# A change to a kernel

A Trainium2 kernel in raw Bass. Each change is traced through the code before it is run; then its result is given, and at the end why.

## The inputs

From the reference program:

~~~python
D_MODEL = 1024
BATCH = 1
SEQ = 512
DEPTH = 1
N_MIXERS = 2
N_ATTN_LAYERS = (DEPTH + N_MIXERS - 1) // N_MIXERS
N_FOURIER_LAYERS = DEPTH // N_MIXERS
N_DIFF_HEADS = 8
DIFF_HEAD_DIM = D_MODEL // N_DIFF_HEADS // 2
DIFF_V_DIM = 2 * DIFF_HEAD_DIM
Q_BLOCK = 128
N_FOURIER_GROUPS = 4
FOURIER_GROUP_DIM = D_MODEL // N_FOURIER_GROUPS
N_EXPERT_GROUPS = 4
EXPERTS_PER_GROUP = 4
N_EXPERTS = N_EXPERT_GROUPS * EXPERTS_PER_GROUP
EXPERT_TOP_K = 2
D_EXPERT = D_MODEL // 2
N_ADA = 6
ADA_INIT_SCALE = 0.5
EPS = 1e-6
DEPTH_2 = 2
N_ATTN_HEADS = 8
HEAD_DIM = D_MODEL // 16
ATTN_DIM = N_ATTN_HEADS * HEAD_DIM
FORGET_BIAS_MEAN = 3.0
POOL_WINDOWS = (2, 4, 8, 16)
N_POOL_GROUPS = len(POOL_WINDOWS)
POOL_GROUP_DIM = D_MODEL // 8
POOL_DIM = N_POOL_GROUPS * POOL_GROUP_DIM
EVEN_IN_DIM = 3 * ATTN_DIM + N_ATTN_HEADS + POOL_DIM
EVEN_MIX_DIM = ATTN_DIM + POOL_DIM
CONV_DIM = D_MODEL
CONV_WIDTH = 31
D_FF = 2816
FFN_CONV_WIDTH = 3
N_EVEN = (DEPTH_2 + 1) // 2
def setup_inputs(seed=0):
    out = dict(first_inputs(seed))
    for name, value in second_inputs(seed + 1).items():
        if name != "x":
            out[name + "_2"] = value
    return out
def setup_inputs(seed=0):
    import zlib
    import numpy as np
    out = dict(_drawn_inputs(seed))
    spreads = {}
    factors = {'norm_mix': 5.969,
     'norm_ffn': 4.306,
     'attn_lam_q1': 200.0,
     'attn_lam_k1': 53.16,
     'attn_lam_q2': 8.0,
     'attn_lam_k2': 8.0,
     'attn_subln': 6.316,
     'router_group_b': 8.0,
     'router_expert_b': 8.0,
     'even_q_norm_g_2': 6.118,
     'even_k_norm_g_2': 4.964,
     'odd_dw_b_2': 3.254,
     'odd_ln_b_2': 6.627,
     'ffn_conv_b_2': 3.172}
    for name, (base, spread) in spreads.items():
        noise = np.random.default_rng([zlib.crc32(name.encode()), seed]).standard_normal(out[name].shape)
        drawn = base * np.exp(spread * noise) if base else spread * noise
        out[name] = __import__('jax').numpy.asarray(drawn.astype(out[name].dtype))
    for name, factor in factors.items():
        out[name] = (out[name] * factor).astype(out[name].dtype)
    return out
~~~

## The kernel

This version passes the check below. Parts that the changes do not touch are left out, as marked.

~~~python
from contextlib import ExitStack
import concourse.bass as bass
from concourse import mybir
F32 = mybir.dt.float32
F32R = mybir.dt.float32r
I32 = mybir.dt.int32
U32 = mybir.dt.uint32
ALU = mybir.AluOpType
ACT = mybir.ActivationFunctionType
AX = mybir.AxisListType
P = 128
T = 512
NT = T // P
D = 1024
KC = D // P
H = 8
# ... lines 17 to 19 left out
FE = 512
FEC = FE // P
FF = 2816
FC = FF // P
WIN = (2, 4, 8, 16)
TAPS = 31
SLOTS = 4
AHEAD = 2
RING = 12
PARTS_M = 6
# ... lines 30 to 41 left out
LAST_FIRST = [KC - 1, KC - 2] + list(range(KC - 2))
# ... lines 43 to 82 left out
class Stream:
    def __init__(self, sem, name, src, raw, hi, lo, loaded=None, before=0):
        self.src, self.raw, self.hi, self.lo = src, raw, hi, lo
        self.loaded = [sem(f"{name}_loaded{s}") for s in range(SLOTS)] if loaded is None else loaded
        self.before = before
        self.hi_done = sem(f"{name}_hi_done")
        self.lo_done = sem(f"{name}_lo_done")
        self.used = sem(f"{name}_used")
    def load(self, sp, i, c, src_i=None):
        s = c % SLOTS
        j = i if src_i is None else src_i
        src = self.src[j:j + 1, s] if isinstance(j, int) else self.src[bass.ds(j, 1), s]
        sp.wait_ge(self.lo_done, i * SLOTS + (c + 1))
        sp.dma_start(self.raw[:, s, :], src).then_inc(self.loaded[s], 16)
    def split_hi(self, act, i, c):
        s = c % SLOTS
        act.wait_ge(self.loaded[s], i * 16 + (self.before + 16 * (c // SLOTS + 1)))
        act.wait_ge(self.used, i * SLOTS + (c + 1))
        act.activation(self.hi[:, s, :], self.raw[:, s, :], ACT.Copy).then_inc(self.hi_done, 1)
    def split_lo(self, dve, i, c):
        s = c % SLOTS
        dve.wait_ge(self.hi_done, i * SLOTS + (c + 1))
        dve.tensor_tensor(self.lo[:, s, :], self.raw[:, s, :], self.hi[:, s, :].bitcast(F32),
                          ALU.subtract).then_inc(self.lo_done, 1)
    def ready(self, pe, i, c):
        pe.wait_ge(self.lo_done, i * SLOTS + (SLOTS + c + 1))
    def multiplied(self, eng, i, c):
        eng.wait_ge(self.used, i * SLOTS + (SLOTS + c + 1))
    def parts(self, c, k, n=P):
        s = c % SLOTS
        return self.hi[:, s, k * n:(k + 1) * n], self.lo[:, s, k * n:(k + 1) * n]
class ExpertStream:
    def __init__(self, sem, src, ring, hi, lo, loaded):
        self.src, self.ring, self.hi, self.lo = src, ring, hi, lo
# ... lines 117 to 119 left out
        self.used = sem("m_used")
    def load(self, sp, base, i, c):
        sp.wait_ge(self.lo_done, base + (c + 1))
        src = self.src[i:i + 1, c] if isinstance(i, int) else self.src[bass.ds(i, 1), c]
        sp.dma_start(self.ring[:, c], src).then_inc(self.loaded[c][0], 16)
    def split_hi(self, act, base, lap, c):
        loaded, before = self.loaded[c % RING]
        act.wait_ge(loaded, lap * 16 + (before + 16 * (c // RING + 1)))
        act.wait_ge(self.used, base + (c + 1))
        act.activation(self.hi[c % PARTS_M], self.ring[:, c % RING], ACT.Copy).then_inc(self.hi_done, 1)
    def split_lo(self, dve, base, c):
        dve.wait_ge(self.hi_done, base + (c + 1))
        dve.tensor_tensor(self.lo[c % PARTS_M], self.ring[:, c % RING], self.hi[c % PARTS_M].bitcast(F32),
                          ALU.subtract).then_inc(self.lo_done, 1)
    def ready(self, pe, base, c):
        pe.wait_ge(self.lo_done, base + (RING + c + 1))
    def multiplied(self, eng, base, c):
        eng.wait_ge(self.used, base + (PARTS_M + c + 1))
    def parts(self, c, k, n):
        return self.hi[c % PARTS_M][:, k * n:(k + 1) * n], self.lo[c % PARTS_M][:, k * n:(k + 1) * n]
def build(nc, a, out):
    ctx = ExitStack()
    with ctx:
# ... lines 143 to 149 left out
        with ExitStack() as st:
            h_hi = sb("h_hi", [P, KC, T], F32R, stack=st)
            h_lo = sb("h_lo", [P, KC, T], F32R, stack=st)
# ... lines 153 to 156 left out
        with ExitStack() as st:
            tmp = sb("tmp", [P, 4, T], stack=st)
# ... lines 159 to 169 left out
        gain_e = sb("gain_e", [P, KC])
# ... lines 171 to 173 left out
        std, rstd = junk[:, 0], junk[:, 1]
# ... lines 175 to 192 left out
        o_ssq, o_std, o_r = o_roots[:, 0], o_roots[:, 1], o_roots[:, 2]
# ... lines 194 to 206 left out
        with ExitStack() as st:
            a_hi = sb("a_hi", [P, KC, T], F32R, stack=st)
            a_lo = sb("a_lo", [P, KC, T], F32R, stack=st)
            v2 = sb("v2", [P, NT, T], stack=st)
# ... lines 211 to 215 left out
            wf_hi = sb("wf_hi", [P, KC, H], F32R, stack=st)
            wf_lo = sb("wf_lo", [P, KC, H], F32R, stack=st)
            nck = sb("nck", [P, 4, T], stack=st)
            qk2 = sb("qk2", [P, 2, 2, T], stack=st)
            sq2 = sb("sq2", [P, 2, T], stack=st)
            negc = sb("negc", [P, T], stack=st)
            r_kept = const[:, CONST["before"].start:CONST["before"].start + T]
            sel = const[:, CONST["before"].start:CONST["dist"].stop].rearrange("p (h c) -> p h c", h=H)
            pt2 = sb("pt2", [P, 2, NT, P], stack=st)
# ... lines 225 to 230 stand in the diff
        with ExitStack() as st:
            with ExitStack() as st2:
                act_out = sb("act_out", [P, KC, T], stack=st2)
            blocks = act_out[:].rearrange("p k (n c) -> p (k n) c", c=32)
            c_lo = sb("c_lo", [P, KC, T], F32R, stack=st)
# ... lines 236 to 244 left out
        with ExitStack() as st:
# ... lines 246 to 252 left out
            rms_t = e_x0[:, 0:4 * P].rearrange("p (n c) -> p n c", n=4)
            gain_sq = e_x0[:, 4 * P:4 * P + 32 * KC].rearrange("p (k c) -> p k c", k=KC)
# ... lines 255 to 270 left out
            gates = sb("gates", [P, 2, NT], stack=st)
# ... lines 272 to 295 left out
        ps = ctx.enter_context(nc.psum_tensor("ps", [P, 8, T], F32))
        SSQ, RB, FIRST = 7, 6, 4
# ... lines 298 to 313 left out
        R_AT = 2 * P
# ... lines 315 to 320 left out
        def C(name, i=0, w=None):
            s = CONST[name]
            return const[:, s] if w is None else const[:, s.start + i:s.start + i + w]
        def PR(name, i=0, w=None):
            s = PARAM[name]
            return param[:, s] if w is None else param[:, s.start + i:s.start + i + w]
# ... lines 327 to 336 left out
        sb_ = Stream(sem, "b", a["w_b"], raw, w_hi, w_lo, in_late, 16 * KC)
        fetched = [sem(f"fetched{s}") for s in range(2)]
        sm = ExpertStream(sem, a["w_m"], ring, [w_hi[:, s] for s in range(SLOTS)] + [m_hi[:, s] for s in range(PARTS_M - SLOTS)],
# ... lines 340 to 345 left out
        x_new, sq_done, sq_free = sems("x_new sq_done sq_free")
        std_done, rstd_done, rms_step, rb_done = sems("std_done rstd_done rms_step rb_done")
# ... lines 348 to 353 left out
        o_std_done, o_r_done, o_scaled, o_tr = sems("o_std_done o_r_done o_scaled o_tr")
        h_turned, h_tok_done, shift_done, h_stored, router_mm = sems("h_turned h_tok_done shift_done h_stored router_mm")
        wr_step, bias_mm, gain_diag_done, shift_in, std_split = sems("wr_step bias_mm gain_diag_done shift_in std_split")
        route, route_sel, route_exp, rounds_done = sems("route route_sel route_exp rounds_done")
# ... lines 358 to 364 left out
        y_evicted, scattered, y_free, y_added, y_turned = sems("y_evicted scattered y_free y_added y_turned")
        y_loaded = in_ada
        late_step, late_hi_done, late_lo_done = lam_step, std_split, route_sel
        out_sem = sem("out_sem")
        w2_in, b_sq, b_ms, b_ln, b_rt, qk_new = sems("w2_in b_sq b_ms b_ln b_rt qk_new")
# ... lines 370 to 375 stand in the diff
        c_stored, c_spread = in_c, y_loaded
        win_step, mix_step, mixed_done, pool_mm = sems("win_step mix_step mixed_done pool_mm")
        g_ck, g_nck, g_s, g_free, g_nm, g_exp, g_r, g_p = sems(
            "g_ck g_nck g_s g_free g_nm g_exp g_r g_p")
        g_tr, g_pt, g_o, g_hi, g_lo = sems("g_tr g_pt g_o g_hi g_lo")
# ... lines 381 to 389 left out
        def shifted_rows(p, g, first, sets):
            n = SHIFTS * (sets - 1) + T
            rows = glu[32 * g:32 * (g + 1), p, first:first + n]
# ... lines 393 to 395 left out
        def _(sp):
# ... lines 397 to 475 left out
            sp.wait_ge(x_new, 5 * KC)
            sp.dma_start(taps_w[:], a["taps_w"]).then_inc(taps_in, 16)
            def shift_rows_of(q, p, first, sets, groups=GROUPS):
                sp.wait_ge(glu_done, q + 3)
                for g in range(groups):
                    sp.dma_start(*shifted_rows(p, g, first, sets)).then_inc(shifted_in[p], 16)
# ... lines 482 to 496 left out
            for n, m in enumerate(LAST_FIRST):
                sp.wait_ge(x_new, 6 * KC + n + 1)
# ... lines 499 to 501 left out
        def _(act):
            norm = [0]
            def rms_square(n, j, k, ready=None, src=x, sem=x_new):
                if j == 0:
                    sqrt_table()
                if ready is not None:
                    act.wait_ge(sem, ready + j + 1)
# ... lines 509 to 518 stand in the diff
                for j, k in enumerate(order):
                    rms_square(n, j, k, ready, src, sem)
            def gained_hi(k, f, ready):
                act.wait_ge(x_new, ready + k + 1)
                act.activation(h_hi[:, k], x[:, k], ACT.Copy, scale=PR("ffn_norm", f * KC + k, 1)).then_inc(hhi_done, 1)
            def split_and_square(stream, i, c0, blocks, n, ready, done=0, behind=None, gain=None):
                for c in range(KC + 1):
                    if done <= c < blocks:
                        stream.split_hi(act, i, c0 + c + AHEAD)
                    if c:
                        if gain is not None:
                            gained_hi(c - 1, gain, ready)
                        rms_square(n, c - 1, c - 1, ready)
                    if behind is not None and c in behind:
                        behind[c]()
            def rms_std(n):
                act.wait_ge(sq_free, 4 + KC * (n + 1))
                act.activation(std, ps[:, sum_bank(n), 0:P], ACT.Sqrt, bias=C("eps"), scale=1.0 / D).then_inc(std_done, 1)
            def hi_parts(at, bias=None, after={}):
                for k in range(KC):
                    act.wait_ge(t_done, at + k + 1)
                    if bias is None:
                        ins = act.activation(h_hi[:, k], tmp[:, k % 4], ACT.Copy)
                    else:
                        ins = act.activation(h_hi[:, k], tmp[:, k % 4], ACT.Identity, bias=bias(k))
                    ins.then_inc(hhi_done, 1)
                    if k in after:
                        sb_.split_hi(act, 0, after[k])
# ... lines 547 to 552 left out
            for k in range(KC):
                if k == KC // 2:
                    act.wait_ge(in_x1, 16)
                act.wait_ge(sq_free, k + 1)
                act.activation(tmp[:, k % 4], x[:, k], ACT.Square).then_inc(sq_done, 1)
# ... lines 558 to 560 left out
            for k in range(KC):
                act.wait_ge(t_done, k + 1)
                act.activation(h_hi[:, k], tmp[:, k % 4], ACT.Identity, bias=mod[:, k:k + 1]).then_inc(hhi_done, 1)
                sa.split_hi(act, 0, k + 1)
            def stage_bias(h):
                if h >= 2:
                    act.wait_ge(s_free, NT * (h - 1))
                act.activation(hd_bias[:, h % 2], C("dist"), ACT.Copy, scale=C("slope", h, 1)).then_inc(hd_ready, 1)
# ... lines 569 to 671 left out
            for t in range(NT):
                act.wait_ge(h_turned, t + 1)
                act.activation(h_tok[:, t].rearrange("p (b c) -> p b c", b=2), ps[:, turned_at(t):turned_at(t) + 2], ACT.Copy,
                               scale=r_tok[:, t:t + 1]).then_inc(h_tok_done, 1)
# ... lines 676 to 691 left out
            def evict_y(base, c, n, s, bank=5):
                sm.multiplied(act, base, c)
                act.wait_ge(y_free, n + 1)
                act.activation(e_y[s][:].rearrange("p (b c) -> p b c", b=2), ps[:, bank:bank + 2], ACT.Copy).then_inc(y_evicted, 1)
            def expert_act(r, e, s):
# ... lines 697 to 711 left out
                if last:
                    act.wait_ge(y_evicted, n + 1)
                    act.activation(late_hi[0], e_y[0][:], ACT.Copy).then_inc(late_hi_done, 1)
            with act.Fori(0, n_rounds) as r:
                base, lap = r * (12 * NE), r * NE
                act.wait_ge(late_hi_done, r + NT)
                for c in range(AHEAD_M):
                    sm.split_hi(act, base, lap, c)
                    if c == 1:
                        act.wait_ge(first_turned, r + 2)
                        act.activation(e0_hi[:, 0:KC // 2].rearrange("p k c -> p (k c)"), ps[:, FIRST], ACT.Copy).then_inc(first_hi, 1)
                act.wait_ge(e_turned, r * NE + 3)
                act.activation(e0_hi[:, KC // 2:].rearrange("p k c -> p (k c)"), ps[:, FIRST + 1], ACT.Copy).then_inc(e_hi_done, 1)
                for c in range(8):
                    sm.split_hi(act, base, lap, c + AHEAD_M)
# ... lines 727 to 735 left out
            act.activation(late_hi[1], e_y[1][:], ACT.Copy).then_inc(late_hi_done, 1)
            sqrt_table()
            sb_.split_hi(act, 0, 0)
            squares_of_both(KC)
            act.wait_ge(rms_step, 2)
            act.activation(std, rms_t[:, 0], ACT.Sqrt, bias=C("eps2"), scale=1.0 / D).then_inc(std_done, 1)
            act.activation(rms_t[:, 1], ps[:, SSQ, 0:P], ACT.Sqrt, bias=C("eps"), scale=1.0 / D).then_inc(std_done, 1)
# ... lines 743 to 757 stand in the diff
                sb_.multiplied(act, 0, (K2 if key else Q2) + 3 * i)
                if i:
                    act.wait_ge(qk_new, 2 * i + key - 1)
                act.activation(sq2[:, key], ps[:, bank], ACT.Square).then_inc(b_sq, 1)
            def ln_qk(i, key):
                act.wait_ge(b_ms, 2 * i + key + 1)
                bank = SSQ if i else 2 + key
                act.activation(sq2[:, key], ps[:, bank], ACT.Ln, bias=C("eps")).then_inc(b_ln, 1)
            def exp_qk(i, key):
                act.wait_ge(b_ln, 2 * i + key + 1)
                act.activation(sq2[:, key], sq2[:, key], ACT.Exp, scale=-0.5).then_inc(b_rt, 1)
            def evict_u(i):
                sb_.multiplied(act, 0, U2 + 3 * i)
                act.activation(u2[:, i, 16:], ps[:, 1], ACT.Copy).then_inc(u2_done, 1)
            def pooled_hi(g):
                act.wait_ge(pool_mm, g + 1)
                act.activation(a_hi[:, NG + g], ps[:, SSQ], ACT.Copy, scale=PR("pool_scale", g, 1)).then_inc(hhi_done, 1)
            def first_neg_c():
                act.wait_ge(g_ck, 1)
                act.activation(nck[:, 0], ps[:, 0], ACT.Copy).then_inc(g_nck, 1)
            def g_exps(g):
                n = (head_step(g)[2] + 1) * P
                act.wait_ge(g_nm, g + 1)
                act.activation(tmp[:, g % 4, 0:n], tmp[:, g % 4, 0:n], ACT.Exp, bias=at_nm[:, g % 2, 0:1],
# ... lines 782 to 789 left out
            def g_out_hi(both):
                i, q = both // NT, both % NT
                act.wait_ge(g_o, both + 1)
                act.activation(a_hi[:, i, q * P:(q + 1) * P], ps[:, RB, 0:P], ACT.Copy).then_inc(g_hi, 1)
            act.wait_ge(f_step, 2)
            act.activation(fl[:, 2], fl[:, 1], ACT.Exp, scale=-1.0).then_inc(f_exp, 1)
# ... lines 796 to 845 left out
            def ffn_act(f, n, t_at, i0, c0):
                rms_std(n)
                sb_.split_hi(act, i0, c0 + AHEAD)
                def up(it, first):
                    for c in range(SLOTS):
# ... lines 851 to 855 left out
                        act.activation(tmp[:, c], ps[:, c], ACT.Identity,
                                       scale=PR_at("ffn_w", it, 6, 3 * p + (f * 2 + val) * 3 * FC + 2),
# ... lines 858 to 879 left out
            def conv_act(it, first, last=False):
                for c in range(SLOTS):
                    if first and c == 1:
                        sb_.split_hi(act, 22, 2 + c + AHEAD)
                    if c % 2:
# ... lines 885 to 894 left out
                        act.activation(part[:, p], glu[:, p, 0:T], ACT.Identity, bias=PR_at("dw_b", it, 2, p),
                                       scale=PR_at("dw_w", it, 2 * TAPS, p * TAPS)).then_inc(prod_done, 1)
                        for j in range(1, POOL_TAPS):
# ... lines 898 to 901 left out
                            act.activation(prod[:, n % 4], glu[:, p, j:j + T], ACT.Copy,
                                           scale=PR_at("dw_w", it, 2 * TAPS, p * TAPS + j)).then_inc(prod_done, 1)
# ... lines 904 to 930 left out
        def _(pe):
            def rms_sum(n, k, src=None):
                pe.wait_ge(sq_done, KC * n + k + 1)
                sum_of(tmp[:, k % 4] if src is None else src[:, k], 0, k == 0, k == KC - 1, bank=sum_bank(n))
            def sum_of(sq, at, first, end, by=None, bank=SSQ, free=True):
                for t in range(NT):
                    last = pe.matmul(ps[32 * t:32 * (t + 1), bank, at:at + P], ones[:, 0:32] if by is None else by, sq[:, t * P:(t + 1) * P],
                                     start=first, stop=end, skip_group_check=True, tile_position=(0, 32 * t))
                if free:
                    last.then_inc(sq_free, 1)
            def rms_three(n, j):
                if j == SUMMED - 1:
                    pe.wait_ge(sq_free, 4 + KC * n + SUMMED)
                    sum_of(squares_of(n), 0, True, False, bank=sum_bank(n), free=False)
                elif j >= SUMMED:
                    pe.wait_ge(sq_done, KC * n + j + 1)
                    sum_of(tmp[:, j % 4], 0, False, j == KC - 1, bank=sum_bank(n))
            def spread(rows, bank, done=rb_done):
                for t in range(NT):
                    last = pe.matmul(ps[:, bank, t * P:(t + 1) * P], C("pick", t * P, P), rows, start=True, stop=True,
                                     skip_group_check=True)
                last.then_inc(done, 1)
            def unread(n, bank=2):
                for _ in range(n):
                    pe.matmul(ps[:, bank], C("ident"), const[:, 0:T], start=True, stop=True, skip_group_check=True)
            def rms_sums(n, src=None, first=0):
                for k in range(first, KC):
                    if k == KC - 1:
                        unread(1)
                    rms_sum(n, k, src)
                unread(2)
                pe.wait_ge(rstd_done, n + 1)
                spread(rstd, RB)
                unread(4)
            def parts_made(k, at):
                pe.wait_ge(hlo_done, at + k + 1)
            def product(dst, w, k, first, last, src_hi=None, src_lo=None):
                hi, lo = w
                a_hi = h_hi[:, k] if src_hi is None else src_hi
                a_lo = h_lo[:, k] if src_lo is None else src_lo
                pe.matmul(dst, hi, a_hi, start=first, stop=False, skip_group_check=True)
                pe.matmul(dst, hi, a_lo, start=False, stop=False, skip_group_check=True)
                return pe.matmul(dst, lo, a_hi, start=False, stop=last, skip_group_check=True)
            def two_products(i, c, banks, at=None, stream=sb_, between=None, src=None):
                stream.ready(pe, i, c + 1)
                for k in range(KC):
                    if between is not None:
                        between(k)
                    if at is not None and at(k) is not None:
                        parts_made(k, at(k))
                    for n in range(2):
                        last = product(ps[:, banks + n], stream.parts(c + n, k), k, k == 0, k == KC - 1,
# ... lines 983 to 994 stand in the diff
            for k in range(KC):
                rms_sum(0, k)
            pe.wait_ge(rstd_done, 1)
            spread(rstd, RB)
            for k in range(KC):
                sa.ready(pe, 0, k)
                parts_made(k, 0)
                if k == 0:
                    pe.wait_ge(rb_copied, 1)
                for b in range(2 * NT):
                    last = product_t(ps[:, b], sa.parts(k, b // NT, T), k, b % NT, k == 0, k == KC - 1)
                    if k == KC - 1 and b < 2 * NT - 1:
                        last.then_inc(v_mm, 1)
                last.then_inc(sa.used, 1)
            def qk_part(c, bank, half):
                if half == 0:
                    sa.ready(pe, 0, c)
                    if c > KC + 2:
                        pe.wait_ge(acc_free, c - KC)
                for k in range(KC // 2 * half, KC // 2 * (half + 1)):
                    last = product(ps[:, bank], sa.parts(c, k), k, k == 0, k == KC - 1)
                if half:
                    last.then_inc(sa.used, 1)
# ... lines 1018 to 1080 left out
            pe.matmul(ps[:, RB, LAM_AT:LAM_AT + 2], ones[0:DH, :], lam_prod[0:DH, :], start=True, stop=True,
                      skip_group_check=True).then_inc(lam_mm, 1)
# ... lines 1083 to 1179 left out
            def slots_of(made):
                pe.wait_ge(onehot_done, made)
                for b in range(2 * NT):
                    last = pe.matmul(ps[:, SSQ, 0:NE * FIELDS], onehot[:, b // NT, b % NT],
                                     tok_table[:, b].rearrange("p e f -> p (e f)"), start=(b == 0), stop=(b == 2 * NT - 1),
                                     skip_group_check=True)
# ... lines 1186 to 1207 left out
            def expert_in(base, c0, bank, second_half=None, src=None, between=None):
                x_hi, x_lo = src or (e_hi, e_lo)
                for b in range(4):
# ... lines 1211 to 1215 left out
                    for j in range(2):
                        hi, lo = sm.parts(c0 + b, j, FE)
# ... lines 1218 to 1228 left out
            def expert_down(base, c0, n, bank=5, src=None, turned_in=None):
# ... lines 1230 to 1233 left out
                for f in range(FEC):
# ... lines 1235 to 1237 left out
                    for half in range(2):
                        hi, lo = sm.parts(c0 + f, half, T)
                        dst = ps[:, bank + half]
# ... lines 1241 to 1243 left out
                    last.then_inc(sm.used, 1)
# ... lines 1245 to 1255 left out
            pe.sem_inc(sm.used, PARTS_M)
# ... lines 1257 to 1276 left out
            pe.wait_ge(sm.used, n_rounds * (12 * NE) + PARTS_M)
            pe.sem_inc(sb_.used, SLOTS)
            pe.wait_ge(y_evicted, n_rounds * NE + 1)
            pe.wait_ge(y_added, NT)
            for k in LAST_FIRST:
                for t in range(NT):
# ... lines 1283 to 1315 stand in the diff
                    last = product(ps[:, bank], sb_.parts(c, k), k, k == 0, k == KC - 1)
                if k1 == KC:
                    last.then_inc(sb_.used, 1)
# ... lines 1319 to 1324 stand in the diff
                        pe.wait_ge(qk_new, 2 * i - 1)
                in_part(Q2 + 3 * i, 3 if i else SSQ, k0, k1)
            def k_part(i, k0, k1):
                if k0 == 0:
                    sb_.ready(pe, 0, K2 + 3 * i)
                    if i:
                        pe.wait_ge(qk_new, 2 * i)
                    else:
                        pe.wait_ge(x_new, 3 * KC)
                in_part(K2 + 3 * i, 5, k0, k1)
            def u_part(i, k0, k1):
                if k0 == 0:
                    sb_.ready(pe, 0, U2 + 3 * i)
                    if i:
                        pe.wait_ge(u2_done, i)
                    else:
                        pe.wait_ge(v2_done, NT)
                in_part(U2 + 3 * i, 1, k0, k1)
            def mean_square(i, key):
# ... lines 1344 to 1350 left out
                bank = SSQ if i else 2 + key
                pe.matmul(ps[:, bank], C("pair"), sq2[:, key], start=True, stop=True, skip_group_check=True).then_inc(b_ms, 1)
# ... lines 1353 to 1358 left out
            def running_sum():
                pe.wait_ge(f_step, 4)
                first = True
                for t in range(NT):
                    for j in range(t + 1):
                        last = pe.matmul(ps[:, RB, (NT + t) * H:(NT + t + 1) * H], C("upto") if j == t else ones[:],
                                         fl[:, 4, j * H:(j + 1) * H], start=first, stop=(j == t), skip_group_check=True)
                        first = False
# ... lines 1367 to 1384 left out
            def g_scores(both):
# ... lines 1386 to 1396 left out
                for j in range(2):
                    pe.matmul(ps[:, 2 * j, q * P:(q + 1) * P], C("ident"), C("causal"), start=False, stop=True,
                              skip_group_check=True).then_inc(g_s, 1)
# ... lines 1400 to 1545 left out
            def taps(it, p, last=False):
# ... lines 1547 to 1552 left out
                for n in range(sets):
                    for g in range(GROUPS):
                        done = pe.matmul(ps[32 * g:32 * (g + 1), 4 + p], blocks[:, at + (g * sets + n)],
                                         shifted[:, p, g, SHIFTS * n:SHIFTS * n + T], start=(n == 0), stop=(n == sets - 1),
                                         skip_group_check=True, tile_position=(0, 32 * g))
# ... lines 1558 to 1597 left out
        def _(dve):
# ... lines 1599 to 1601 left out
            def normalise(h_at, gain, bias=None, after={}):
                def chunk(k):
                    dve.scalar_tensor_tensor(out=tmp[:, k % 4], in0=x[:, k], scalar=gain(k), in1=ps[:, RB],
                                             op0=ALU.mult, op1=ALU.mult).then_inc(t_done, 1)
                def lo(k):
                    dve.wait_ge(hhi_done, h_at + k + 1)
                    if bias is None:
                        ins = dve.tensor_tensor(h_lo[:, k], tmp[:, k % 4], h_hi[:, k].bitcast(F32), ALU.subtract)
                    else:
                        ins = dve.scalar_tensor_tensor(out=h_lo[:, k], in0=tmp[:, k % 4], scalar=bias(k),
                                                       in1=h_hi[:, k].bitcast(F32), op0=ALU.add, op1=ALU.subtract)
                    ins.then_inc(hlo_done, 1)
                chunk(0)
                chunk(1)
                for k in range(KC):
                    lo(k)
                    if k + 2 < KC:
                        chunk(k + 2)
                    if k in after:
                        sb_.split_lo(dve, 0, after[k])
# ... lines 1622 to 1817 left out
                link(dve.tensor_copy(numbers[:, n // 2, n % 2], C("tok")))
            link(dve.tensor_scalar(numbers[:, 1, 1], C("tok"), float(T), None, ALU.add))
            for j in range(LATE):
                link(dve.tensor_scalar(dst_late[:, j:j + 1], C("tok")[:, 0:1], FAR, float(2 * T + j), ALU.mult, ALU.add))
# ... lines 1822 to 1927 left out
            def hidden_lo(n, hi=hid_hi[:], lo=hid_lo[:]):
                dve.wait_ge(hid_hi_done, n + 1)
                dve.tensor_tensor(lo.rearrange("p f c -> p (f c)"), ps[:, 4], hi.bitcast(F32).rearrange("p f c -> p (f c)"),
                                  ALU.subtract).then_inc(hid_lo_done, 1)
# ... lines 1932 to 1938 left out
            def expert_dve(r, e):
# ... lines 1940 to 1942 left out
                for c in range(8, 20):
                    if not last or c + AHEAD_M < 24:
                        sm.split_lo(dve, base, c + AHEAD_M)
# ... lines 1946 to 1959 left out
                slots_wanted()
            dve.sem_inc(hid_done, 1)
            dve.sem_inc(hid_lo_done, 1)
            dve.sem_inc(e_lo_done, 1)
            dve.wait_ge(rounds_done, 1)
# ... lines 1965 to 1970 stand in the diff
                dve.wait_ge(slot_idx, r * 3 + 1)
                dve.scalar_tensor_tensor(out=slot_rows_f[:], in0=over(slot_table[:, :, 2], 1, [P, 2, NE]), scalar=-4096.0,
                                         in1=slot_table[:, :, 0:2].rearrange("p e f -> p f e"), op0=ALU.mult, op1=ALU.add)\
                   .then_inc(slot_idx, 1)
# ... lines 1975 to 1981 stand in the diff
                sm.split_lo(dve, base, 1)
                sm.split_lo(dve, base, 2)
                dve.wait_ge(e_hi_done, r * NE + 1)
                dve.tensor_tensor(e0_lo[:, KC // 2:].rearrange("p k c -> p (k c)"), ps[:, FIRST + 1],
                                  e0_hi[:, KC // 2:].bitcast(F32).rearrange("p k c -> p (k c)"), ALU.subtract).then_inc(e_lo_done, 1)
                sm.split_lo(dve, base, 3)
                for c in range(4, 8 + AHEAD_M):
                    sm.split_lo(dve, base, c)
# ... lines 1990 to 1995 left out
            dve.wait_ge(sm.lo_done, n_rounds * (12 * NE) + RING)
# ... lines 1997 to 2005 left out
            for j in range(LATE):
                dve.tensor_tensor(onehot[:, j], over(token_at[:, j], 2, [P, NT, P]), over(C("iota"), 1, [P, NT, P]),
                                  ALU.is_equal).then_inc(late_lo_done, 1)
            for j in range(LATE):
                dve.wait_ge(late_hi_done, n_rounds + (NT + j))
# ... lines 2011 to 2022 stand in the diff
            dve.tensor_tensor(rms_t[:, 0], ps[:, SSQ, P:2 * P], rms_t[:, 3], ALU.add).then_inc(rms_step, 1)
            dve.wait_ge(std_done, 3)
# ... lines 2025 to 2034 stand in the diff
            for k in range(KC):
                dve.scalar_tensor_tensor(out=x[:, k], in0=x[:, k], scalar=PR("norm_final", k, 1), in1=ps[:, RB - 1],
                                         op0=ALU.mult, op1=ALU.mult).then_inc(x_new, 1)
                if k == KC // 2:
                    sb_.split_lo(dve, 0, Q2 + 1)
# ... lines 2040 to 2044 left out
            dve.tensor_tensor(fl[:, 0].rearrange("p (t h) -> p t h", t=NT),
                              ps[:, RB, 0:NT * H].rearrange("p (t h) -> p t h", t=NT),
                              over(PR("b_f"), 1, [P, NT, H]), ALU.add).then_inc(mix_step, 1)
# ... lines 2048 to 2053 left out
            dve.scalar_tensor_tensor(out=fl[:, 4], in0=fl[:, 0], scalar=0.0, in1=fl[:, 3], op0=ALU.min,
                                     op1=ALU.subtract).then_inc(f_step, 1)
            dve.wait_ge(f_mm, V_MM + 3)
            dve.tensor_copy(cq[:].rearrange("p t h -> p (t h)"), ps[:, RB, NT * H:2 * NT * H]).then_inc(f_step, 1)
            sb_.split_lo(dve, 0, Q2 + 4)
            dve.wait_ge(f_mm, V_MM + 4)
            dve.tensor_scalar(negc[0:H], ps[0:H, RB], -1.0, None, ALU.mult).then_inc(negc_done, 1)
# ... lines 2061 to 2067 left out
            def mix(g):
                w = win[:, g]
                dve.wait_ge(win_step, (g + 1) * (g + 2) // 2)
                dve.tensor_tensor(fix16[:, g % 2], w[:, 16:32], C("invcount", 16 * g, 16), ALU.mult).then_inc(mix_step, 1)
                dve.scalar_tensor_tensor(out=w[:, 32:], in0=w[:, 32:], scalar=1.0 / WIN[g],
                                         in1=u2[:, g, 32:], op0=ALU.mult, op1=ALU.subtract).then_inc(mix_step, 1)
                dve.wait_ge(mix_step, 2 * g + 3)
                dve.tensor_tensor(w[:, 16:32], fix16[:, g % 2], u2[:, g, 16:32], ALU.subtract).then_inc(mixed_done, 1)
# ... lines 2076 to 2216 left out
            def taps_dve(it, p):
# ... lines 2218 to 2221 left out
                for n in range(DVE_TAPS):
# ... lines 2223 to 2229 left out
                    src = part[:, p:p + 1] if on and on not in before else acc
# ... lines 2231 to 2249 left out
            def last_taps():
# ... lines 2251 to 2253 left out
                for n in range(LAST_TAPS):
                    j = TAPS - LAST_TAPS + n
                    src, w, acc = glu[:, p, j:j + T], PR("dw_w", q * TAPS + j, 1), fresh[n % 2]
# ... lines 2257 to 2331 left out
        def _(pool):
# ... lines 2333 to 2411 left out
            def window(g, d):
                n, w = g * (g + 1) // 2 + d, 2 ** d
                src = u2[:, g] if d == 0 else win[:, g] if (g - d) % 2 else win_tmp[:]
# ... lines 2415 to 2567 left out
~~~

## The check

Each version is built for the chip and then run in the instruction-level simulator with its race detector on. The run must end, and the outputs must be finite and agree with the reference within bounds. A version can fail by a data race, a semaphore race, a deadlock, NaN or inf, wrong values, a read of memory that it has not written, or a refusal by the build. The simulator fills memory that was never written with NaN and refuses most reads of bytes that still belong to an earlier tile. The race detector takes semaphore waits and drains, with what follows from them, as order. Queue order serves between TensorE's matmuls and transposes, except in the row-tile case below; on another engine it does not order a compute instruction's write after an earlier compute instruction's read, whatever the distance. It also counts as data races, when nothing orders them, two engines on one PSUM bank and 32-partition quadrant, reads included; two matmuls from different row tiles of one tiling mode into one bank and quadrant; and two Pool instructions in which different Q7 cores both read or both write the same 16 partitions, the cores being counted from each operand's start partition. A wait on an engine's compute instruction covers its earlier compute instructions. Most reads of SBUF or PSUM bytes last written under another tensor's name are refused, padding included.

## Change 1, to the kernel above

~~~diff
--- before.py
+++ after.py
@@ -225,6 +225,7 @@
             fl = sb("fl", [P, 5, NT * H], stack=st)
             cq, fix16 = o_std, o_r.rearrange("p t h -> p (t h)").rearrange("p (n c) -> p n c", n=2)
             gain_q = o_ssq[:, 0, 0:1]
+            r2_tok = o_ssq[:, 1, 0:NT]
         with ExitStack() as st:
             gv_hi = sb("gv_hi", [P, FC, T], F32R, stack=st)
             gv_lo = sb("gv_lo", [P, FC, T], F32R, stack=st)
@@ -370,6 +371,7 @@
         v2_done, zeroed, u2_done = sems("v2_done zeroed u2_done")
         wf_hi_done, f_mm, f_copied = lam_e, v_mm, cond_done
         wf_done = sem("wf_done")
+        plain_hi, plain_lo, r2_mm = o_scaled, o_tr, route_exp
         f_step, f_exp = sems("f_step f_exp")
         negc_done, glu_zero = ones_done, rb_copied
         sel_done = sem("sel_done")
@@ -509,10 +511,23 @@
                 act.wait_ge(sq_free, KC * n + j + 1)
                 act.activation(tmp[:, j % 4], src[:, k], ACT.Square).then_inc(sq_done, 1)
             def squares_of_both(ready):
-                for j, k in enumerate(LAST_FIRST):
-                    act.wait_ge(x_new, ready + j + 1)
-                    act.wait_ge(sq_free, KC * 2 + max(4, 2 * j - 2))
-                    act.activation(tmp[:, j % 4], x[:, k], ACT.Square).then_inc(sq_done, 1)
+                def plain(k):
+                    act.wait_ge(x_new, ready + k + 1)
+                    act.activation(a_hi[:, k], x[:, k], ACT.Copy, scale=gain_e[:, k:k + 1]).then_inc(plain_hi, 1)
+                def square(k):
+                    act.wait_ge(sq_free, KC * 2 + max(4, 2 * k - 2))
+                    act.activation(tmp[:, k % 4], x[:, k], ACT.Square).then_inc(sq_done, 1)
+                for k in range(KC // 2):
+                    plain(k)
+                    square(k)
+                for k in range(KC // 2, KC):
+                    plain(k)
+                act.wait_ge(y_turned, KC)
+                sb_.split_hi(act, 0, 1)
+                for k in range(KC // 2, KC):
+                    square(k)
+                sb_.split_hi(act, 0, 2)
+                sb_.split_hi(act, 0, 3)
             def sqrt_table():
                 act.activation(scrap[:, 0:1], ones[:, 0:1], ACT.Sqrt)
             def rms_squares(n, ready=None, src=x, order=range(KC), sem=x_new):
@@ -743,15 +758,15 @@
             act.sem_inc(sq_done, KC)
             act.wait_ge(w2_in, 32)
             act.activation(wf_hi[:], w_f[:], ACT.Copy).then_inc(wf_hi_done, 1)
-            sb_.split_hi(act, 0, 1)
-            hi_parts(2 * KC, after={2: 2, 5: 3})
+            hi_parts(2 * KC)
             for c in range(Q2, Q2 + 3):
                 sb_.split_hi(act, 0, c)
+            act.wait_ge(rms_step, 3)
+            sb_.multiplied(act, 0, SLOTS - 1)
+            for t in range(NT):
+                act.activation(v2[:, t], ps[:, t], ACT.Copy, scale=r2_tok[:, t:t + 1]).then_inc(v2_done, 1)
             act.wait_ge(f_mm, V_MM + 1)
             act.activation(negc[0:H], ps[0:H, 4], ACT.Copy).then_inc(f_copied, 1)
-            sb_.multiplied(act, 0, SLOTS - 1)
-            for t in range(NT):
-                act.activation(v2[:, t], ps[:, t], ACT.Copy).then_inc(v2_done, 1)
             sb_.split_hi(act, 0, Q2 + 3)
             def square_qk(i, key):
                 bank = 5 if key else 3 if i else SSQ
@@ -983,12 +998,13 @@
                                        *(() if src is None else (src[0][:, k], src[1][:, k])))
                         if k == KC - 1:
                             last.then_inc(stream.used, 1)
-            def product_t(dst, w, k, t, first, last):
+            def product_t(dst, w, k, t, first, last, src=None):
                 hi, lo = w
+                x_hi, x_lo = src or (h_hi, h_lo)
                 tok = slice(t * P, (t + 1) * P)
-                pe.matmul(dst, h_hi[:, k, tok], hi, start=first, stop=False, skip_group_check=True)
-                pe.matmul(dst, h_lo[:, k, tok], hi, start=False, stop=False, skip_group_check=True)
-                return pe.matmul(dst, h_hi[:, k, tok], lo, start=False, stop=last, skip_group_check=True)
+                pe.matmul(dst, x_hi[:, k, tok], hi, start=first, stop=False, skip_group_check=True)
+                pe.matmul(dst, x_lo[:, k, tok], hi, start=False, stop=False, skip_group_check=True)
+                return pe.matmul(dst, x_hi[:, k, tok], lo, start=False, stop=last, skip_group_check=True)
             pe.sem_inc(sa.used, SLOTS)
             pe.sem_inc(sq_free, 4)
             pe.wait_ge(ones_done, 1)
@@ -1283,33 +1299,43 @@
                     pe.matmul(ps[:, k, t * P:(t + 1) * P], y_tok[:, 0, t, k * P:(k + 1) * P], C("ident"), start=(t == 0),
                               stop=False, is_transpose=True, skip_group_check=True)
             pe.wait_ge(late_lo_done, 3 + 2 * LATE)
-            for k in LAST_FIRST:
+            for k in range(KC):
                 for j in range(LATE):
                     for part in (late_hi, late_lo):
                         last = pe.matmul(ps[:, k], part[j][:, k * P:(k + 1) * P], onehot[:, j].rearrange("p t c -> p (t c)"),
                                          start=False, stop=(j == LATE - 1 and part is late_lo), skip_group_check=True)
                 last.then_inc(y_turned, 1)
-            pe.wait_ge(x_new, KC + 2)
-            for j, k in enumerate(LAST_FIRST):
-                pe.wait_ge(sq_done, 2 * KC + j + 1)
-                sum_of(tmp[:, j % 4], 0, j == 0, j == KC - 1)
-                sum_of(tmp[:, j % 4], P, False, j == KC - 1, gain_sq[:, k])
-            unread(2)
-            pe.wait_ge(rstd_done, 3)
-            spread(rstd, RB)
-            unread(2)
-            pe.wait_ge(wf_done, 1)
+            def sums_of_both(first):
+                for k in range(first, first + KC // 2):
+                    pe.wait_ge(sq_done, 2 * KC + k + 1)
+                    sum_of(tmp[:, k % 4], 0, k == 0, k == KC - 1)
+                    sum_of(tmp[:, k % 4], P, False, k == KC - 1, gain_sq[:, k])
             for c in range(SLOTS):
                 sb_.ready(pe, 0, c)
                 for k in (2 * c, 2 * c + 1):
-                    parts_made(k, 2 * KC)
+                    pe.wait_ge(plain_lo, H + k + 1)
                     for t in range(NT):
-                        last = product_t(ps[:, t], sb_.parts(c, k % 2, T), k, t, k == 0, k == KC - 1)
-                    gates = product(ps[0:H, 4], (wf_hi[:, k], wf_lo[:, k]), k, k == 0, k == KC - 1)
-                last.then_inc(sb_.used, 1)
-                if c == 0:
-                    pe.wait_ge(rstd_done, 4)
-                    spread(rms_t[:, 2], RB - 1)
+                        if k == 0:
+                            pe.wait_ge(x_new, KC + t + 1)
+                        last = product_t(ps[:, t], sb_.parts(c, k % 2, T), k, t, k == 0, k == KC - 1, (a_hi, a_lo))
+                    if k % 2:
+                        last.then_inc(sb_.used, 1)
+                    if k < 2:
+                        pe.wait_ge(x_new, 2 * KC)
+                        sums_of_both(k * (KC // 2))
+                    if k == 2:
+                        pe.wait_ge(std_done, 3)
+                        pe.matmul(ps[:, SSQ, R_AT:R_AT + NT], std, C("pick").rearrange("p (t c) -> p t c", t=NT)[:, :, 0], start=True,
+                                  stop=True, skip_group_check=True).then_inc(r2_mm, 1)
+                    if k == 3:
+                        pe.wait_ge(rstd_done, 3)
+                        spread(rstd, RB)
+                        pe.wait_ge(rstd_done, 4)
+                        spread(rms_t[:, 2], RB - 1)
+            pe.wait_ge(wf_done, 1)
+            for k in range(KC):
+                parts_made(k, 2 * KC)
+                gates = product(ps[0:H, 4], (wf_hi[:, k], wf_lo[:, k]), k, k == 0, k == KC - 1)
             gates.then_inc(f_mm, 1)
             def in_part(c, bank, k0, k1):
                 for k in range(k0, k1):
@@ -1319,6 +1345,8 @@
             def q_part(i, k0, k1):
                 if k0 == 0:
                     sb_.ready(pe, 0, Q2 + 3 * i)
+                    if i == 0:
+                        pe.wait_ge(rms_step, 3)
                     if i == 1:
                         pe.wait_ge(b_ln, 2)
                     elif i:
@@ -1965,6 +1993,7 @@
             n_rounds = dve.value_load(rounds[0:1, 0:1], min_val=1, max_val=NT)
             with dve.Fori(0, n_rounds) as r:
                 base = r * (12 * NE)
+                sm.split_lo(dve, base, 0)
                 dve.wait_ge(slots_done, r + 1)
                 dve.wait_ge(idx_ready, r * COPIES + 1)
                 dve.tensor_copy(slot_table[:].rearrange("p e f -> p (e f)"), ps[:, SSQ, 0:NE * FIELDS]).then_inc(slot_idx, 1)
@@ -1975,7 +2004,6 @@
                 dve.wait_ge(slot_idx, r * 3 + 2)
                 dve.tensor_scalar(slot_rows[:], slot_rows_f[:], 4096.0, None, ALU.add).then_inc(slot_idx, 1)
                 dve.tensor_tensor(slot_gate[:], slot_table[:, :, 3], slot_table[:, :, 4], ALU.add)
-                sm.split_lo(dve, base, 0)
                 dve.wait_ge(first_hi, r + 2)
                 dve.tensor_tensor(e0_lo[:, 0:KC // 2].rearrange("p k c -> p (k c)"), ps[:, FIRST],
                                   e0_hi[:, 0:KC // 2].bitcast(F32).rearrange("p k c -> p (k c)"), ALU.subtract).then_inc(first_lo, 1)
@@ -2011,12 +2039,28 @@
                 dve.tensor_tensor(late_lo[j], e_y[j][:], late_hi[j].bitcast(F32), ALU.subtract).then_inc(late_lo_done, 1)
             gain = over(PR("norm_final"), 2, [P, KC, 32])
             dve.tensor_tensor(gain_sq, gain, gain, ALU.mult)
-            for n, k in enumerate(LAST_FIRST):
-                dve.wait_ge(y_turned, n + 1)
+            dve.tensor_tensor(gain_e[:], PR("norm_final"), PR("even_norm"), ALU.mult)
+            sb_.split_lo(dve, 0, 0)
+            def updated(k):
+                dve.wait_ge(y_turned, k + 1)
                 dve.scalar_tensor_tensor(out=x[:, k], in0=ps[:, k], scalar=mod[:, 5 * KC + k:5 * KC + k + 1],
                                          in1=x[:, k], op0=ALU.mult, op1=ALU.add).then_inc(x_new, 1)
-            sb_.split_lo(dve, 0, 0)
-            dve.tensor_tensor(gain_e[:], PR("norm_final"), PR("even_norm"), ALU.mult)
+            def plain(k):
+                dve.wait_ge(plain_hi, H + k + 1)
+                dve.scalar_tensor_tensor(out=a_lo[:, k], in0=x[:, k], scalar=gain_e[:, k:k + 1], in1=a_hi[:, k].bitcast(F32),
+                                         op0=ALU.mult, op1=ALU.subtract).then_inc(plain_lo, 1)
+            for n in range(2):
+                updated(2 * n)
+                updated(2 * n + 1)
+                plain(n)
+            for k in range(4, KC):
+                updated(k)
+            for k in range(2, 5):
+                plain(k)
+            sb_.split_lo(dve, 0, 1)
+            for k in range(5, KC):
+                plain(k)
+            sb_.split_lo(dve, 0, 2)
             dve.wait_ge(sq_free, 4 + KC * 4)
             dve.tensor_scalar(rms_t[:, 3], ps[:, SSQ, 0:P], C("eps"), None, ALU.mult).then_inc(rms_step, 1)
             dve.wait_ge(rms_step, 1)
@@ -2025,10 +2069,13 @@
             dve.reciprocal(rstd, std).then_inc(rstd_done, 1)
             dve.wait_ge(std_done, 4)
             dve.reciprocal(rms_t[:, 2], rms_t[:, 1]).then_inc(rstd_done, 1)
+            dve.wait_ge(r2_mm, 2 + 1)
+            dve.reciprocal(r2_tok, ps[:, SSQ, R_AT:R_AT + NT]).then_inc(rms_step, 1)
+            sb_.split_lo(dve, 0, 3)
             dve.wait_ge(wf_hi_done, 1 + 1)
             dve.tensor_tensor(wf_lo[:], w_f[:], wf_hi[:].bitcast(F32), ALU.subtract).then_inc(wf_done, 1)
             dve.wait_ge(rb_done, 3)
-            normalise(2 * KC, lambda k: gain_e[:, k:k + 1], after={2: 1, 5: 2, 7: 3})
+            normalise(2 * KC, lambda k: gain_e[:, k:k + 1])
             sb_.split_lo(dve, 0, Q2)
             dve.tensor_scalar(gain_q[:], PR("q_norm"), DH ** -0.5, None, ALU.mult).then_inc(f_step, 1)
             dve.wait_ge(rb_done, 4)
~~~

### Trace

1. The hunks, in order.
   - `r2_tok = o_ssq[:, 1, 0:NT]`: a new [128, 4] view in `o_roots`.
   - `plain_hi, plain_lo, r2_mm` become second names for `o_scaled`, `o_tr`, `route_exp`.
   - `squares_of_both`: ACT also writes `a_hi[:, k]`, squares in plain order, and issues `sb_.split_hi` 1 to 3 after `y_turned >= KC`.
   - ACT tail: `hi_parts` loses its splits; `v2` is evicted from banks 0 to 3 with scale `r2_tok`, after `rms_step >= 3`, ahead of the `negc` copy.
   - `product_t` gains `src`.
   - PE: late products run in order 0 to 7. V products read `a_hi`/`a_lo`. Sums into SSQ (bank 7) sit inside k = 0 and 1, a new matmul into `ps[:, SSQ, R_AT:R_AT + NT]` at k = 2, the spreads into banks 6 and 5 at k = 3. Gates follow in bank 4.
   - `q_part` waits `rms_step` 3 for i = 0.
   - DVE: `sm.split_lo(dve, base, 0)` moves to the round's head; `updated` and `plain` interleave; a reciprocal writes `r2_tok`; `normalise` loses its splits.

2. Does `sm.split_lo(dve, base, 0)` at the round's head close a cycle? It waits `hi_done >= base + 1`. ACT's round begins with `late_hi_done >= r + NT`, then `sm.split_hi` for c = 0, before it asks for `first_turned`. No printed ACT wait there needs this round's DVE work. `slot_gate` has no increment, but `first_lo` is incremented after it on the same engine. The SP loads and the PE lines before the loop are left out; the printed lines show no cycle.

3. Do the renamed order and `updated` agree? PE finishes bank k in order 0 to 7 and raises `y_turned` to k + 1. `updated(k)` waits for k + 1 and raises `x_new` to KC + k + 1. ACT `plain(k)` waits `x_new >= 8 + k + 1`. `gain_e` is written on DVE before the first `x_new` increment, so that wait covers it too.

4. The square ring. `square(k)` waits `sq_free >= 16 + max(4, 2k - 2)`.
   - k = 0 to 3: 20, the value after two norms and the initial 4.
   - k = 4 reuses `tmp[:, 0]` and waits for 22, reached after both sums of k = 0.
   - k = 7 waits for 28, after both sums of k = 3.
   - After k = 7 the count is 36, which is DVE's `4 + KC * 4`. The counts match.

5. Is there a deadlock through the interleaving?
   - DVE runs `updated` 0, 1, `plain(0)`, `updated` 2, 3, `plain(1)`, `updated` 4 to 7, then `plain` 2 to 4. ACT's `plain` 0 to 3 need `x_new` up to 12 and its first four squares need 20 only.
   - PE at k = 0 needs lo chunk 0 (`lo_done` 5, split before `updated`), `plain_lo` H + 1, and `x_new` up to 16, all reachable.
   - PE then sums k = 0 to 3, which frees squares 4 to 7; at k = 1 it sums those.
   - PE at k = 2 needs `lo_done` 6, from `split_lo` 1, after ACT's `split_hi` 1. That one waits `y_turned >= 8`, already raised.
   - DVE's `split_lo` 3 follows the reciprocal, which needs `r2_mm`, raised at k = 2. No cycle appears.

6. Banks 0 to 3 for V: each first product waits `x_new >= KC + t + 1`, which comes after DVE has read bank t. Banks 4 to 7 are touched only after `x_new >= 2 * KC`.

7. The new matmul at k = 2:
   `pe.wait_ge(std_done, 3)` and then `pe.matmul(ps[:, SSQ, R_AT:R_AT + NT], std, ...)`.
   It writes all 128 partitions of bank 7, columns 256 to 259. Who else uses bank 7 then? On ACT, unchanged:
   `act.activation(std, rms_t[:, 0], ACT.Sqrt, ...).then_inc(std_done, 1)`
   `act.activation(rms_t[:, 1], ps[:, SSQ, 0:P], ACT.Sqrt, ...).then_inc(std_done, 1)`.
   DVE takes `std` at `std_done >= 3` and `rms_t[:, 1]` at `std_done >= 4`. So the value 3 marks the first of the pair, and the second, which reads bank 7, raises 4.

8. Does another wait order PE's write after that ACT read?
   - k = 2 waits `sb_.ready(pe, 0, 1)`, from DVE's `split_lo` 1, which precedes the `rms_step` work.
   - `plain_lo >= H + 3` comes from DVE's `plain(2)`, also earlier.
   - `x_new >= 2 * KC` is earlier still.
   - `rstd_done` 3 and 4 are waited only at k = 3, after this matmul.
   - The matmul itself waits on `std_done` 3 and nothing later.
   In the other direction, ACT waits `rms_step >= 2` and then issues both square roots with no wait on `r2_mm`. The two accesses are unordered both ways.

9. Do disjoint columns excuse it? The Trainium skill's PSUM page states that two engines in one bank and one 32-partition quadrant collide even at disjoint columns, a TensorE write against a ScalarE read included. Here all four quadrants are shared. The removed arrangement wrote nothing to bank 7 between the sums and the second square root, and its later spreads went to banks 6 and 5. By waits alone, DVE's own bank-7 reads are safe: `rms_t[:, 3]` and `rms_t[:, 0]` precede `std`, and the reciprocal follows `r2_mm`.

10. Remaining places.
   - `v2` scale: `rms_step >= 3` comes from the reciprocal into `r2_tok`, which closes that read; `multiplied(SLOTS - 1)` covers all V products.
   - `q_part` i = 0 overwrites bank 7 only after `rms_step` 3, so after the reciprocal read it.
   - `std` is an fp32 SBUF stationary operand and the moving view is strided fp32 in SBUF; both are legal.
   - Which bytes `a_hi` shares with expert buffers, and where `late_lo` lies against `w_lo` slot 0, is decided in left-out lines.

11. Weighing. Waits, counts and banks hold elsewhere in the printed lines. The matmul into `ps[:, SSQ, R_AT:R_AT + NT]` waits for `std_done` 3 while ACT's read of the same bank raises 4. The pair lacks an order on every schedule, so a detector that judges by waits should report it. The forecast is a data race, a PSUM bank conflict.

Verdict before the run: it fails with a data race (chance of passing: 5 in 100).

### Result

The version failed with a data race.

~~~text
PsumBankConflict: PSUM bank conflict (core 0): PE WRITE(ps) and the earlier Activation READ(ps) both use PSUM bank 7, partitions 0-31, and nothing orders them: the earlier instruction is Activation instruction #535 and engine PE is only synchronized with Activation instructions through #534.
Prior Instruction I-1664 : ACT Activation out=[dt.float32@e_x0_set+128:[[1024, 128], [1, 128]]] in=[dt.float32@ps_set+3584:[[4096, 128], [1, 128]], dt.float32@const_set:[[2259, 128], [1, 1]], 0.0009765625, 0] func=ActivationFunctionType.Sqrt  update:S[std_done]++1
Current Instruction I-5399 :  PE Matmult wait:S[std_done]>=3 out=[dt.float32@ps_set+3840:[[4096, 128], [1, 4]]] in=[dt.float32@const_set+3:[[2259, 128], [128, 4]], dt.float32@junk_set:[[256, 128], [1, 128]]] start_tensor_calc=True stop_tensor_calc=True tile_size=(128, 128) tile_position=(0, 0)  update:S[route_exp]++1
~~~

## Trying a fix

Steps 7 and 8 found this fault: Activation #535 is the second square root, reading `ps[:, SSQ, 0:P]`, while `std_done` 3 orders PE only through #534. The new matmul must wait for `std_done` 4; waiting there keeps its position and both square roots unchanged.

~~~diff
--- before.py
+++ after.py
@@ -1325,5 +1325,5 @@
                         sums_of_both(k * (KC // 2))
                     if k == 2:
-                        pe.wait_ge(std_done, 3)
+                        pe.wait_ge(std_done, 4)
                         pe.matmul(ps[:, SSQ, R_AT:R_AT + NT], std, C("pick").rearrange("p (t c) -> p t c", t=NT)[:, :, 0], start=True,
                                   stop=True, skip_group_check=True).then_inc(r2_mm, 1)
~~~

With 4, both ACT instructions are complete before PE writes bank 7; the earlier DVE reads are covered through `rms_step` 2. ACT raises 3 and 4 back to back and waits on no PE work between them, so no cycle is added. No count or allocation changes. The remaining risk is a hidden second fault: the `route_exp` base, or bytes that `a_hi`, `a_lo` or `r2_tok` share with other buffers in left-out lines. A pass is likely. Chance of passing: 80 in 100.

The patched version passed the check.

The run confirms that waiting for `std_done` 4 orders the pair and that no second fault the check can see lay behind it; the patched version was not run on a chip. The patch cures the fault and gives up only the overlap of the second square root with the new matmul and the PE instructions queued behind it. Placing the matmul at k = 3, after `rstd_done` 4, would also order it, but that was not run.

## Why change 1 failed

The rule that decides is the one in the Trainium skill's PSUM page, restated in step 9: bank and quadrant count, not columns. Before the change, PE's next printed write to bank 7 after the sums was the i = 0 `q_part`, and PE had by then waited for `rstd_done` 4, which DVE raises after `std_done` 4. By that page the hardware does not arbitrate: a collision raises `PSUM_COLLISION`, and colliding reads mostly return wrong data.

The trace in hindsight. The forecast was right. Step 8 decided it, by listing what PE has waited for at k = 2 and finding nothing later than `std_done` 3; step 9 supplied the bank-and-quadrant rule. These hold when recounted: bank 7 columns 256 to 259, the `sq_free` targets 20, 22, 28 and 36, `x_new` 12 and 16, `lo_done` 5 and 6, and `rms_step` 3.

Step 10 left open the bytes that `a_hi` and `late_lo` share with other buffers, and step 2 the SP and PE lines not printed. The patched version differs from the failing one by the one wait, so none of these fails the check. The trace named no second fault.

To carry over. When a change adds a matmul into a PSUM bank and quadrant that another engine also reads or writes, check that each such access is ordered before the matmul or after it. A wait that covers only the producer of the matmul's operand may stop short of the last access; disjoint columns in the same bank and quadrant do not help.
